# A change to a kernel

A Trainium2 kernel in raw Bass. Each change is traced through the code before it is run; then its result is given, and at the end why.

## The inputs

From the reference program:

~~~python
D_MODEL = 1024
BATCH = 1
SEQ = 512
DEPTH = 1
CHUNK = 64
POOL_GROUPS = 4
POOL_WINDOWS = (2, 4, 8, 16)
POOL_WIDTH = D_MODEL // 2
POOL_GROUP_DIM = POOL_WIDTH // POOL_GROUPS
SB_HEAD_DIM = 64
SB_HEADS = D_MODEL // 128
SB_WIDTH = SB_HEADS * SB_HEAD_DIM
SB_BLOCK = 128
MEM_LEN = 256
X_HEADS = 4
X_HEAD_DIM = D_MODEL // 16
X_WIDTH = X_HEADS * X_HEAD_DIM
N_BRANCHES = 3
D_FF = -(-8 * D_MODEL // (3 * 256)) * 256
RMS_EPS = 1e-6
IN_WIDTH = POOL_WIDTH + 3 * SB_WIDTH + X_WIDTH + N_BRANCHES * D_MODEL
DEPTH_2 = 2
N_MIXERS = 2
N_HGRN_LAYERS = (DEPTH_2 + 1) // 2
N_MLA_LAYERS = DEPTH_2 // 2
HGRN_EXPAND = 128
HGRN_HEADS = D_MODEL // HGRN_EXPAND
HGRN_VDIM = D_MODEL // HGRN_HEADS
HGRN_CHUNK = 64
MLA_HEADS = D_MODEL // 128
MLA_NOPE = 128
MLA_ROPE = 64
MLA_QK_HEAD = MLA_NOPE + MLA_ROPE
MLA_V_HEAD = 128
MLA_Q_LORA = D_MODEL // 4
MLA_KV_LORA = D_MODEL // 4
ROPE_THETA = 10000.0
Q_BLOCK = 128
D_FF_2 = 2816
FFN_CONV = 3
_drawn_inputs = setup_inputs
def setup_inputs(seed=0):
    out = dict(first_inputs(seed))
    for name, value in second_inputs(seed + 1).items():
        if name != "x":
            out[name + "_2"] = value
    return out
def setup_inputs(seed=0):
    import zlib
    import numpy as np
    out = dict(_drawn_inputs(seed))
    spreads = {}
    factors = {'pool_scale': 3.601,
     'norm_mem': 8.0,
     'norm_mix_post': 3.002,
     'norm_ffn_pre': 2.834,
     'norm_ffn_post': 4.221,
     'norm_mix_2': 5.392,
     'norm_ffn_2': 4.335,
     'hgrn_out_norm_2': 7.423,
     'mla_q_a_norm_2': 8.0,
     'mla_kv_a_norm_2': 8.0,
     'mla_q_norm_2': 8.0,
     'mla_k_norm_2': 8.0,
     'ffn_conv_b_2': 8.0}
    for name, (base, spread) in spreads.items():
        noise = np.random.default_rng([zlib.crc32(name.encode()), seed]).standard_normal(out[name].shape)
        drawn = base * np.exp(spread * noise) if base else spread * noise
        out[name] = __import__('jax').numpy.asarray(drawn.astype(out[name].dtype))
    for name, factor in factors.items():
        out[name] = (out[name] * factor).astype(out[name].dtype)
    return out
~~~

## The kernel

This version passes the check below. Parts that the changes do not touch are left out, as marked.

~~~python
from contextlib import ExitStack
import numpy as np
import concourse.bass as bass
from concourse import mybir
P = 128
S = 512
D = 1024
KD = D // P
M = 256
FF = 2816
NFF = FF // P
GROUPS = (12, NFF - 12)
# ... lines 13 to 52 left out
    def mark(self, *event):
        self.n += 1
        assert self.table.setdefault(event, self.n) == self.n, event
        return self.sem, 1
    def at(self, *event):
        return self.sem, self.table[event] if self.counted else 0
class NoInstruction:
    def then_inc(self, sem, by):
        return self
# ... lines 62 to 71 left out
    def wait_ge(self, sem, value):
        if self.real and self.met.get(id(sem), 0) < value:
            self.met[id(sem)] = value
            self.op.wait_ge(sem, value)
# ... lines 76 to 79 left out
class Memory:
    def __init__(self, nc, ctx):
# ... lines 82 to 87 left out
        self.nh = sb("normed_high", KD * TILE, F32R)
        self.nl = sb("normed_low", KD * TILE, F32R)
# ... lines 90 to 99 left out
        self.a_bank = ctx.enter_context(nc.psum_tensor("ps_attend", [P, 4 * 512], F32))
        self.T = Signal(sem("s_tensor_done"))
        self.A = Signal(sem("s_scalar_done"))
        self.V = Signal(sem("s_vector_done"))
# ... lines 104 to 106 left out
        self.s_lo = sem("s_weights_low")
# ... lines 108 to 120 left out
    def gb(self, b, w=512, off=0):
        return self.g_bank[:, b * 512 + off:b * 512 + off + w]
    def ab(self, b, w=512, off=0):
        return self.a_bank[:, b * 512 + off:b * 512 + off + w]
    def bank(self, b, w=512):
# ... lines 126 to 152 left out
def unit_of(m, *event):
    return m.U.table[event] - 1
def high_to(m, s, u):
    while s.unit <= min(u, m.n_units - 1):
        high(m, s)
# ... lines 158 to 170 left out
def pe_tile(m, t, event, out, xh, xl, quarters=range(4)):
    base = take_unit(m, t)
    w = TILE
    for q in quarters:
        pairs = [(kb, xh[:, kb * w:(kb + 1) * w], xl[:, kb * w:(kb + 1) * w]) for kb in (2 * q, 2 * q + 1)]
        ins = products(m, t, out, base, pairs, start=q == 0, stop=q == 3)
        if q == 3:
            ins.then_inc(*m.U.mark(*event))
            t.unit += 1
# ... lines 180 to 189 left out
def pe_wide(m, t, kb, events, xh, xl, bank=None, half=()):
    bank = bank or m.gb
# ... lines 192 to 235 left out
def residual_tile(m, j):
    sl = slice(j * TILE, (j + 1) * TILE)
    return m.h[:, sl], m.nh[:, sl], m.nl[:, sl]
def low_done(m, stage, j, half):
    return (m.G if stage == "hgrn" and j >= GPSIMD_LOWS else m.V).at(*piece_event(stage, "low", j, half))
def pe_norm_start(m, t, stage, events):
    if stage == "hgrn":
        t.wait_ge(*m.A.at("ffn0out", "rstd", 1))
    for kb, half in pieces(stage):
# ... lines 245 to 247 left out
        pe_wide(m, t, kb, events, m.nh, m.nl, half=half)
# ... lines 249 to 252 left out
    elif stage != "ffn0":
# ... lines 254 to 267 left out
def act_norm_start(m, s, stage, first):
    first = unit_of(m, *first)
# ... lines 270 to 276 left out
def dve_scaled(m, v, dst, ps, scale=1.0):
    if scale == 1.0:
        return v.op.tensor_tensor(dst, ps, m.rstd[:, 0:dst.shape[1]], ALU.mult)
    return v.op.scalar_tensor_tensor(out=dst, in0=ps, scalar=scale, in1=m.rstd[:, 0:dst.shape[1]], op0=ALU.mult,
                                     op1=ALU.mult)
def pe_keep_busy(m, t, bank, widths):
    for w in widths:
        t.op.matmul(bank[:, 0:w], m.col("ones", 0, P), m.col("levels", 0, w), start=True, stop=True)
# ... lines 285 to 425 left out
    bank = pool_bank(g)
# ... lines 427 to 433 left out
    s.op.activation(dst, m.gb(pool_bank(g)), ACT.Identity, scale=m.col("pool_scale", g))\
# ... lines 435 to 443 left out
def dve_pool(m, v, g, between):
# ... lines 445 to 449 left out
    elif g:
        v.wait_ge(*m.T.at("in", "total"))
    dve_scaled(m, v, p, m.gb(pool_bank(g))).then_inc(*m.V.mark("pool", "token", g))
# ... lines 453 to 470 left out
def pe_cross(m, t):
    keys, vals, xq, prob, pt = cross_tiles(m)
    def tile(tb, half):
        bank = pool_bank(tb + 1)
# ... lines 475 to 479 left out
        pe_tile(m, t, event, m.gb(bank), m.nh, m.nl, (2 * half, 2 * half + 1))
# ... lines 481 to 492 left out
    for tb in range(TB):
# ... lines 494 to 499 left out
        else:
            t.wait_ge(*m.A.at("pool", "scaled", 1))
            pe_tile(m, t, ("stick", "k", 0), m.gb(3), m.nh, m.nl, (0,))
# ... lines 503 to 507 left out
    pe_tile(m, t, ("stick", "k", 0), m.gb(3), m.nh, m.nl, (1,))
# ... lines 509 to 518 left out
    pe_tile(m, t, ("stick", "k", 0), m.gb(3), m.nh, m.nl, (2, 3))
    pe_pool(m, t, TB - 1)
    for u in range(2):
        base = take_unit(m, t)
        for k in range(4):
# ... lines 524 to 527 left out
            elif k > 1:
# ... lines 529 to 535 left out
def act_cross(m, s):
# ... lines 537 to 545 left out
    for tb in range(TB):
# ... lines 547 to 553 left out
        if tb:
            probs(tb - 1)
            high_to(m, s, unit_of(m, "pool", tb) + SLOTS)
            act_pool(m, s, tb - 1)
    probs(TB - 1)
    high_to(m, s, unit_of(m, "stick", "q", 0) + SLOTS)
# ... lines 560 to 564 left out
    for u in range(2):
        if u:
            high_to(m, s, unit_of(m, "stick", "k", 0) + SLOTS)
# ... lines 568 to 575 left out
def dve_cross(m, v):
# ... lines 577 to 580 left out
    for j in range(2):
        v.wait_ge(*m.U.at("cross", "q", j))
        dve_scaled(m, v, xq[:, j * TILE:(j + 1) * TILE], m.gb(j)).then_inc(*m.V.mark("cross", "q", j))
# ... lines 584 to 700 left out
def pe_stick_pooled(m, t, i):
    base = take_unit(m, t)
    for half in range(2):
# ... lines 704 to 706 left out
        elif i:
# ... lines 708 to 715 left out
def pe_stick(m, t, i):
    vt = stick_tiles(m)[2]
    for n, name in enumerate(("q", "k", "v")):
        if i:
            t.wait_ge(*(m.V.at("stick", "pooled", i - 1, 0) if n == 2 else m.V.at("stick", f"gate{2 * n}", i - 1, 1)))
        elif n == 2:
# ... lines 722 to 724 left out
        pe_tile(m, t, ("stick", name, i), stick_bank(m, n, i), m.nh, m.nl)
# ... lines 726 to 732 left out
    pe_tile(m, t, ("stick", "gate0", i, 0), m.gb(0), m.nh, m.nl)
    pe_tile(m, t, ("stick", "gate2", i, 0), m.gb(1), m.nh, m.nl)
    pe_stick_suffix(m, t, i, 0)
    t.wait_ge(*m.V.at("stick", "gate0", i, 0))
    pe_tile(m, t, ("stick", "gate0", i, 1), m.gb(0), m.nh, m.nl)
    pe_stick_scores(m, t, i, 1)
    t.wait_ge(*m.V.at("stick", "gate2", i, 0))
    pe_tile(m, t, ("stick", "gate2", i, 1), m.gb(1), m.nh, m.nl)
# ... lines 741 to 764 left out
def act_stick(m, s, i):
    vtok = stick_tiles(m)[3]
    keep = [m.rstd2, m.ss[:, :]]
    first = unit_of(m, "stick", "v", i) - 2
# ... lines 769 to 807 left out
def dve_stick(m, v, i):
# ... lines 809 to 819 left out
    def gate0(half):
        v.wait_ge(*m.U.at("stick", "gate0", i, half))
        dve_scaled(m, v, keep[half], m.gb(0)).then_inc(*m.V.mark("stick", "gate0", i, half))
    def gate2(half):
        v.wait_ge(*m.U.at("stick", "gate2", i, half))
        dve_scaled(m, v, m.sq_tile(half), m.gb(1)).then_inc(*m.V.mark("stick", "gate2", i, half))
        v.wait_ge(*m.A.at("stick", "gate2", i, half))
        v.wait_ge(*m.A.at("cross", "kept", 7))
        v.op.tensor_tensor(y(half), y(half), m.sq_tile(half), ALU.mult).then_inc(*m.V.mark("stick", "gated", i, half))
# ... lines 829 to 835 left out
    for n, (name, dst) in enumerate((("q", q), ("k", k), ("v", vt))):
# ... lines 837 to 840 left out
        dve_scaled(m, v, dst, stick_bank(m, n, i), 0.125 if n == 0 else 1.0).then_inc(*m.V.mark("stick", name, i))
# ... lines 842 to 856 left out
def pe_merge(m, t):
    for j in range(0, KD, 2):
        for n in range(2):
            t.wait_ge(*(m.V.at("merge", "gate", j - 2 + n) if j else m.V.at("stick", "gate0" if n == 0 else "gate2", 3, 1)))
            pe_tile(m, t, ("merge", "gate", j + n), m.gb(n), m.nh, m.nl)
# ... lines 862 to 865 left out
        for n in range(2):
            t.wait_ge(*(m.V.at("merge", "gated", j - 2 + n) if j else m.V.at("stick", "pooled", 3, n)))
# ... lines 868 to 884 left out
def dve_merge(m, v):
    for j in range(0, KD, 2):
        for n in range(2):
# ... lines 888 to 890 left out
            dve_scaled(m, v, m.sq_tile(n), m.gb(n)).then_inc(*m.V.mark("merge", "gate", j + n))
            if j == 0 and n == 0:
                dve_stick_low_out(m, v, 3)
        for n in range(2):
# ... lines 895 to 897 left out
            v.op.tensor_tensor(m.sq_tile(n), m.sq_tile(n), m.gb(2 + n), ALU.mult)\
                .then_inc(*m.V.mark("merge", "gated", j + n))
            v.wait_ge(*m.V.at("merge", "gated", j + n))
# ... lines 901 to 907 left out
def pe_project_mix(m, t):
# ... lines 909 to 912 left out
    for j in range(WIDE, KD - 1):
        t.wait_ge(*(m.V.at("merge", "gate", 2 + j) if 3 < j < 6 else m.V.at("merge", "gated", 7 if j == 3 else 6)))
        pe_tile(m, t, ("mixed", j), mixed_bank(m, j), hi, lo)
# ... lines 916 to 955 left out
def act_project_mix(m, s):
    first = unit_of(m, "mixed", 0)
# ... lines 958 to 978 left out
    return m.bank(j) if stage == "hgrn" and j >= WIDE else m.big_tile(j)
def act_post_norm(m, s, before, stage, gain):
    late = fourth_unit(m, stage)
    for n, (j, half) in enumerate(pieces(stage)):
# ... lines 983 to 993 left out
        elif half != (0,) and j < 3:
# ... lines 995 to 1048 left out
def fourth_unit(m, stage):
    return unit_of(m, *(("ffn0", "up", 0, 0, 0) if stage == "ffn0" else ("hgrn", "f", 0))) + WIDE
def units_by_vector(m):
    return (fourth_unit(m, "ffn0"), fourth_unit(m, "hgrn") - 1, unit_of(m, "mla", "values", 1, TB - 1),
            unit_of(m, "ffn2", "projected", 2))
# ... lines 1054 to 1070 left out
def pe_down_bank_free(m, t, n, g, b):
# ... lines 1072 to 1074 left out
    elif n:
        t.wait_ge(*m.V.at(stage, "low", g, count - 2 + (b - 4) // 2))
    elif g:
# ... lines 1078 to 1080 left out
def pe_ffn(m, t, n):
    stage = f"ffn{n}"
    pe_norm_start(m, t, stage, [(stage, "up", 0, k // 2, k % 2) for k in range(WIDE)])
    for g, count in enumerate(GROUPS):
        for idx in range(count):
            for half in range(2):
# ... lines 1087 to 1091 left out
                elif idx > 1:
                    t.wait_ge(*m.V.at(stage, "scaled", g, 0 if idx == 4 and n == 0 and g == 0 else idx - 2, half))
                elif g and n == 0:
                    t.wait_ge(*m.A.at(stage, "kept", 0, b))
                elif g:
                    t.wait_ge(*m.V.at(stage, "residual", 0, b))
                out = ffn_bank(m, n, g, idx, half)
                if n == 0 and g == 0 and (idx, half) == (2, 0):
                    pe_tile(m, t, (stage, "up", g, idx, half), out, m.nh, m.nl, (0, 1, 2))
                    pe_norm_total(m, t, stage)
                    pe_tile(m, t, (stage, "up", g, idx, half), out, m.nh, m.nl, (3,))
                else:
                    pe_tile(m, t, (stage, "up", g, idx, half), out, m.nh, m.nl)
# ... lines 1105 to 1139 left out
def act_ffn(m, s, n):
# ... lines 1141 to 1145 left out
    for g, count in enumerate(GROUPS):
        s.tables(SILU)
        for idx in range(count):
            for half in range(2):
                y, c = ffn_y(m, n, idx, half), 22 * half + tile0 + idx
                s.wait_ge(*m.V.at(stage, "scaled", g, idx, half))
                if n:
                    if idx > 1:
                        s.wait_ge(*(m.V.at(stage, "low", g, idx - 2) if half else m.A.at(stage, "silu", g, idx - 2)))
                    elif g:
# ... lines 1156 to 1158 left out
                high_to(m, s, unit_of(m, stage, "up", g, idx, half) + SLOTS)
# ... lines 1160 to 1169 left out
        last = unit_of(m, stage, "out", g, KD - 1)
        if n == 1 and g == 0:
            high_to(m, s, last - 3)
            act_rope(m, s)
        high_to(m, s, last + (SLOTS - 1 if n else SLOTS - 2))
        for j in range(KD):
# ... lines 1176 to 1178 left out
            elif n == 0 and j < KD - 1:
                s.wait_ge(*m.V.at(stage, "kept", g, j))
                act_square(m, s, stage + "out", j, branch_tile(m, "hgrn", j))
            elif n == 0:
# ... lines 1183 to 1187 left out
            elif n == 1 and g:
# ... lines 1189 to 1195 left out
def dve_ffn(m, v, n):
# ... lines 1197 to 1201 left out
    for g, count in enumerate(GROUPS):
        for idx in range(count):
# ... lines 1204 to 1206 left out
            for half in range(2):
                y, u, c = ffn_y(m, n, idx, half), m.sq_tile(half), 22 * half + tile0 + idx
                v.wait_ge(*m.U.at(stage, "up", g, idx, half))
                dve_scaled(m, v, u if n else y, ffn_bank(m, n, g, idx, half))\
# ... lines 1211 to 1227 left out
        for j in range(KD):
            f, (h, _, _) = m.big_tile(j), residual_tile(m, j)
            if n == 0 and g:
                out = branch_tile(m, "hgrn", j)
# ... lines 1232 to 1239 left out
            elif n == 1 and g:
                dve_residual(m, v, "mla", j, m.bank(j), ffn_out(m, stage, g, j), "g_mix2_1")
            elif n:
# ... lines 1243 to 1257 left out
def pe_post_ffn(m, t):
    t.wait_ge(*m.V.at("ffn0", "kept", 1, 1))
    pe_keep_busy(m, t, m.gb(1), (512, 256))
    pe_half_total(m, t, "ffn0out", 0)
    pe_keep_busy(m, t, m.gb(1), (128,))
    pe_half_total(m, t, "ffn0out", 1)
    pe_keep_busy(m, t, m.gb(1), (512, 512, 256))
# ... lines 1265 to 1272 left out
def pe_fourth_tile(m, t, stage, tile, quarters):
    begun = quarters[0] > 0
    base = take_unit(m, t, 0 if begun else WIDE)
    pairs = [(kb, m.high_tile(tile + kb), m.high_tile(tile + 8 + kb)) for q in quarters for kb in (2 * q, 2 * q + 1)]
# ... lines 1277 to 1280 left out
def pe_project_out(m, t, stage, rest):
    for j in range(WIDE + 1, KD):
        t.wait_ge(*m.V.at(stage, "residual", j - 4))
        pe_tile(m, t, (stage, "projected", j), m.gb(j % 4), *rest)
    for j in (4, 5, 6):
        t.wait_ge(*m.V.at(stage, "residual", j))
def act_project_out(m, s, stage, gain):
    first = unit_of(m, stage, "projected", 0)
# ... lines 1289 to 1297 left out
    raw = m.col("hgrn_lb", 0, 8)
    v.op.tensor_tensor(m.small[:, 24:32], raw, raw, ALU.subtract).then_inc(*m.V.mark("bounds", "raw"))
def dve_lower_bounds(m, v):
    lb, e, oml = m.small[:, 16:24], m.small[:, 24:32], m.small[:, 32:40]
    v.wait_ge(*m.A.at("bounds", "exp"))
    v.op.reciprocal(lb, e).then_inc(*m.V.mark("bounds", "part"))
    v.wait_ge(*m.V.at("bounds", "part"))
    v.op.tensor_tensor(e, e, lb, ALU.mult).then_inc(*m.V.mark("bounds", "share"))
    v.wait_ge(*m.V.at("bounds", "share"))
    v.op.tensor_tensor(lb, e, e, ALU.subtract).then_inc(*m.V.mark("bounds", "low"))
    v.wait_ge(*m.V.at("bounds", "low"))
    v.op.tensor_scalar(oml, lb, -1.0, 1.0, ALU.mult, ALU.add).then_inc(*m.V.mark("bounds"))
def act_lower_bounds(m, s):
    e = m.small[:, 24:32]
    s.wait_ge(*m.V.at("bounds", "raw"))
    s.op.activation(e, e, ACT.Exp).then_inc(*m.A.mark("bounds", "exp"))
class Head:
    def __init__(self, m, i=0):
        t, n = m.big_tile, i % 2
        self.key, self.qs, self.pair = t(2 * n), t(2 * n + 1), t(2 * n, 2)
        self.cum, self.next_cum = t(4 + n), t(5 - n)
        self.sg, self.vt, self.vtok, self.diag, self.eg, self.kb, self.tmp, self.o, self.qf = (t(k) for k in range(6, 15))
        self.cross = m.big[:, 15 * TILE:15 * TILE + 768]
        self.k0, self.q3 = (m.big[:, 16 * TILE + 256 + n * P:16 * TILE + 256 + (n + 1) * P] for n in range(2))
        places = [t(17), m.sq_tile(0), m.sq_tile(1), m.col("w_mix", 0, S)]
        self.xs = [places[(len(LEVELS) * i + n) % 4] for n in range(len(LEVELS))]
def level_before(i, n, back):
    k = len(LEVELS) * i + n - back
    return divmod(k, len(LEVELS)) if k >= 0 else None
def blocks(ap):
    return ap.rearrange("p (c t) -> p c t", c=TB)
def segments(ap, w):
    return ap.rearrange("p (n a w) -> p n a w", a=2, w=w)
def halves(ap, w):
    a = segments(ap, w)
    return a[:, :, 0, :], a[:, :, 1, :]
def left_and_right(pair, w):
    return bass.AP(pair.tensor, pair.offset, [list(pair.ap[0]), [2 * w, S // (2 * w)], [TILE + w, 2], [1, w]])
def level_bank(n):
    return 0 if n % 2 else 3
def out_bank(m, i):
# ... lines 1339 to 1344 stand in the diff
    bank = out_bank(m, i)
    if i < KD - 1:
        t.wait_ge(*m.V.at("hgrn", "q", i + 1))
    t.wait_ge(*m.A.at("hgrn", "vtok", i))
    t.wait_ge(*m.A.at("hgrn", "cross", i))
    t.wait_ge(*m.V.at("hgrn", "kept", i, LAST))
    for c in range(TB):
        t.op.matmul(bank[:, c * P:(c + 1) * P], x.vtok[:, c * P:(c + 1) * P], x.diag[:, c * P:(c + 1) * P], start=c == 0,
                    stop=False, skip_group_check=True)
    for c, a, b in ((0, 0, 384), (1, 384, 640), (2, 640, 768)):
        ins = t.op.matmul(bank[:, (c + 1) * P:(c + 1) * P + b - a], x.vtok[:, c * P:(c + 1) * P], x.cross[:, a:b], start=False,
                          stop=c == 2, skip_group_check=True)
    ins.then_inc(*m.T.mark("hgrn", "out", i))
def head_squares(m):
    return m.high_tile(16), m.high_tile(17), m.high_tile(18)[:, 0:P]
def pe_finish(m, t, i):
    hi, lo, ones = head_squares(m)
    if i:
        t.wait_ge(*m.A.at("hgrn", "cross", i))
    if i == KD - 1:
        t.wait_ge(*m.A.at("hgrn", "head_square", i))
        pe_sum_over_partitions(m, t, ("hgrn", "total", i), m.ab(1), m.ss[:, :])
    else:
        t.wait_ge(*m.A.at("hgrn", "ones"))
        t.wait_ge(*m.V.at("hgrn", "square_low", i))
        pe_split_sum(m, t, ("hgrn", "total", i), m.ab(1), ones, (hi, lo))
def pe_pairs(m, t, left, right, event, bank, w):
    n = max(w, 32)
    for c in range(0, S, P):
        for o in range(0, P, n if w < 32 else 2 * n):
            rows = slice(c + o, c + o + n)
            cols = rows if w < 32 else slice(c + o + n, c + o + 2 * n)
            ins = t.op.matmul(m.ab(bank)[o:o + n, cols], left[:, rows], right[:, cols], start=c == 0, stop=c == S - P,
                              skip_group_check=True)
    ins.then_inc(*m.T.mark(*event))
def pe_level(m, t, i, n):
    x = Head(m, i).xs[n]
    t.wait_ge(*m.V.at("hgrn", "factors", i, n))
    if n > 1:
        t.wait_ge(*m.V.at("hgrn", "kept", i, n - 2))
    elif n:
        t.wait_ge(*m.V.at("hgrn", "kept_own", i))
    elif not i:
        t.wait_ge(*m.A.at("hgrn", "rstd"))
    pe_pairs(m, t, x, x, ("hgrn", "pairs", i, n), level_bank(n), LEVELS[n])
def pe_across(m, t, i):
    x = Head(m, i)
    t.wait_ge(*m.V.at("hgrn", "across", i))
    if i == 0:
        t.wait_ge(*m.V.at("hgrn", "f", 1))
    else:
        t.wait_ge(*m.A.at("hgrn", "head_rstd", i - 1))
    kb, qf = x.kb, x.qf
    for kk, qq, out, first in ((kb[:, 0:P], qf[:, P:2 * P], 0, 1), (x.k0, qf[:, 2 * P:3 * P], 128, 0),
                               (x.k0, x.q3, 256, 0), (kb[:, P:2 * P], qf[:, 2 * P:3 * P], 384, 0),
                               (kb[:, P:2 * P], x.q3, 512, 1), (kb[:, 2 * P:3 * P], qf[:, 3 * P:4 * P], 640, 0)):
        ins = t.op.matmul(m.ab(1, P, out), kk, qq, start=bool(first), stop=False, skip_group_check=True)
    ins.then_inc(*m.T.mark("hgrn", "cross", i))
# ... lines 1403 to 1433 stand in the diff
        pe_level(m, t, i, 1)
        q_tile((0, 1))
        pe_level(m, t, i, 2)
        q_tile((2, 3))
        pe_across(m, t, i)
        v_tile((0,))
# ... lines 1440 to 1479 stand in the diff
        t.wait_ge(*m.A.at("hgrn", "o", KD - 2))
        t.wait_ge(*m.A.at("hgrn", "vtok", KD - 1))
    pe_wide(m, t, kb, [("ffn1", "projected", j) for j in range(WIDE)], m.bigr[:, 0:8 * TILE], m.bigr[:, 8 * TILE:16 * TILE])
def pe_recurrence(m, t):
    pe_norm_start(m, t, "hgrn", [("hgrn", "f", 0), ("hgrn", "q", 0), ("hgrn", "v", 0)])
    for i in range(KD):
        pe_head(m, t, i)
    pe_attend(m, t, KD - 1)
    pe_project_step(m, t, 5)
    pe_finish(m, t, KD - 1)
    pe_project_step(m, t, 6)
    t.wait_ge(*m.V.at("hgrn", "g", KD - 1))
    pe_fourth_tile(m, t, "ffn1", 0, (0, 1))
    pe_project_step(m, t, 7)
    pe_fourth_tile(m, t, "ffn1", 0, (2, 3))
    pe_project_out(m, t, "ffn1", (m.bigr[:, 0:8 * TILE], m.bigr[:, 8 * TILE:16 * TILE]))
def act_attend(m, s, i):
    x = Head(m, i)
    s.wait_ge(*m.T.at("hgrn", "out", i))
    if i:
        s.wait_ge(*m.T.at("hgrn", "total", i - 1))
        s.wait_ge(*m.V.at("hgrn", "low_out", i - 1))
    s.op.activation(m.ss[:, :], out_bank(m, i), ACT.Square).then_inc(*m.A.mark("hgrn", "head_square", i))
    s.op.activation(x.o, out_bank(m, i), ACT.Copy).then_inc(*m.A.mark("hgrn", "o", i))
    if i < KD - 1:
        s.wait_ge(*m.A.at("hgrn", "head_square", i))
        s.op.activation(head_squares(m)[0], m.ss[:, :], ACT.Copy).then_inc(*m.A.mark("hgrn", "square_high", i))
def act_head_rstd(m, s, i):
    s.tables(LOGEXP)
    s.wait_ge(*m.T.at("hgrn", "total", i))
    if i:
        s.wait_ge(*m.V.at("hgrn", "normed", i - 1))
    act_rstd(m, s, ("hgrn", "head_rstd", i), m.rstd2, m.ab(1), P)
def act_high_out(m, s, i):
    s.wait_ge(*m.V.at("hgrn", "gated", i))
    s.op.activation(m.high_tile(i), Head(m).o, ACT.Copy).then_inc(*m.A.mark("hgrn", "high_out", i))
def act_decays(m, s, i, n):
    x = Head(m, i).xs[n]
    s.wait_ge(*m.V.at("hgrn", "distances", i, n))
    s.op.activation(x, x, ACT.Exp).then_inc(*m.A.mark("hgrn", "decays", i, n))
def act_sigmoid(m, s, i):
    tmp = Head(m).tmp
    s.tables(LOGEXP)
    s.wait_ge(*m.V.at("hgrn", "f", i))
    s.op.activation(tmp, tmp, ACT.Exp, scale=-1.0).then_inc(*m.A.mark("hgrn", "f_exp", i))
    s.wait_ge(*m.A.at("hgrn", "f_exp", i))
    s.op.activation(tmp, tmp, ACT.Ln, bias=m.col("one")).then_inc(*m.A.mark("hgrn", "f_ln", i))
    s.wait_ge(*m.A.at("hgrn", "f_ln", i))
    s.op.activation(tmp, tmp, ACT.Exp, scale=-1.0).then_inc(*m.A.mark("hgrn", "f", i))
def act_log(m, s, i):
    tmp = Head(m).tmp
    s.tables(LOGEXP)
    s.wait_ge(*m.V.at("hgrn", "forget", i))
    s.op.activation(tmp, tmp, ACT.Ln).then_inc(*m.A.mark("hgrn", "log", i))
def act_silu(m, s, what, i, tile):
    s.tables(SILU)
    s.wait_ge(*m.V.at("hgrn", what, i))
    s.op.activation(tile, tile, ACT.Silu).then_inc(*m.A.mark("hgrn", what, i))
# ... lines 1538 to 1544 stand in the diff
        act_attend(m, s, i - 1)
        s.wait_ge(*m.T.at("hgrn", "cross", i - 1))
    s.tables(LOGEXP)
    s.wait_ge(*m.V.at("hgrn", "cum", i))
    s.op.activation(x.eg, x.cum, ACT.Exp).then_inc(*m.A.mark("hgrn", "eg", i))
    act_decays(m, s, i, 2)
    high_to(m, s, u + (2 if i else 3))
    for c in range(TB):
        sl = slice(c * P, (c + 1) * P)
        ins = s.op.activation(x.kb[:, sl], x.cum[:, sl], ACT.Exp, scale=-1.0, bias=x.cum[:, sl.stop - 1:sl.stop])
    ins.then_inc(*m.A.mark("hgrn", "to_end", i))
    act_decays(m, s, i, 3)
    s.wait_ge(*m.T.at("hgrn", "vtok", i))
# ... lines 1558 to 1570 stand in the diff
    s.tables(LOGEXP)
    act_decays(m, s, i, 5)
    if i:
        act_high_out(m, s, i - 1)
    act_decays(m, s, i, 6)
    s.wait_ge(*m.T.at("hgrn", "cross", i))
    s.op.activation(x.cross, m.ab(1, 768), ACT.Copy).then_inc(*m.A.mark("hgrn", "cross", i))
    if last:
# ... lines 1579 to 1585 stand in the diff
    act_norm_start(m, s, "hgrn", ("hgrn", "f", 0))
    s.op.activation(head_squares(m)[2], m.col("ones", 0, P), ACT.Copy).then_inc(*m.A.mark("hgrn", "ones"))
    act_sigmoid(m, s, 0)
    high_to(m, s, unit_of(m, "hgrn", "g", 0) + 3)
    act_log(m, s, 0)
    act_silu(m, s, "q", 0, x.qs)
    s.tables(LOGEXP)
    act_decays(m, s, 0, 0)
    act_decays(m, s, 0, 1)
    for i in range(KD):
        act_head(m, s, i)
    act_silu(m, s, "g", KD - 1, x.sg)
    act_attend(m, s, KD - 1)
    act_head_rstd(m, s, KD - 1)
    act_high_out(m, s, KD - 1)
    act_project_out(m, s, "ffn1", "g_ffn2_0")
def dve_distances(m, v, i, n):
    x, w = Head(m, i), LEVELS[n]
    (g0, g1), (x0, x1) = halves(x.cum, w), halves(x.xs[n], w)
    mid = g0[:, :, w - 1:w].broadcast_to([P, S // (2 * w), w])
    before = level_before(i, n, 4)
    if before:
        v.wait_ge(*m.T.at("hgrn", "pairs", *before))
    v.op.tensor_tensor(x0, mid, g0, ALU.subtract)
    v.op.tensor_tensor(x1, g1, mid, ALU.subtract).then_inc(*m.V.mark("hgrn", "distances", i, n))
def dve_factors(m, v, i, n):
    x, w = Head(m, i), LEVELS[n]
    v.wait_ge(*m.A.at("hgrn", "decays", i, n))
    if n == 0:
        v.wait_ge(*m.A.at("hgrn", "q", i))
    xs = segments(x.xs[n], w)
    v.op.tensor_tensor(xs, xs, left_and_right(x.pair, w), ALU.mult).then_inc(*m.V.mark("hgrn", "factors", i, n))
def dve_level_there(m, v, i, n):
    v.wait_ge(*m.T.at("hgrn", "pairs", i, n))
    v.wait_ge(*(m.V.at("hgrn", "kept", i, n - 1) if n else m.V.at("hgrn", "kept_own", i)))
def dve_keep_level(m, v, i, n):
    w, pairs = LEVELS[n], P // (2 * LEVELS[n])
    mask = halves(m.col("levels", n * P, P), w)[1].bitcast(U32)
    mask = mask.broadcast_to([P, TB, w]) if pairs == 1 else mask.unsqueeze(1).broadcast_to([P, TB, pairs, w])
    part = lambda ap: blocks(ap).rearrange("p c (n a w) -> p c n a w", a=2, w=w)[:, :, :, 1, :]
    v.op.copy_predicated(part(Head(m).diag), mask, part(m.ab(level_bank(n)))).then_inc(*m.V.mark("hgrn", "kept", i, n))
def dve_wait_only(m, v):
    v.op.tensor_copy(m.small[:, 48:49], m.small[:, 16:17])
def dve_forget(m, v, i):
    x = Head(m, i)
    v.wait_ge(*m.A.at("hgrn", "f", i))
    v.op.tensor_scalar(x.tmp, x.tmp, m.small[:, 32 + i:33 + i], m.small[:, 16 + i:17 + i], ALU.mult, ALU.add)\
        .then_inc(*m.V.mark("hgrn", "bounded", i))
    v.wait_ge(*m.V.at("hgrn", "bounded", i))
    if i > 1:
        v.wait_ge(*m.T.at("hgrn", "own", i - 2))
    v.op.tensor_scalar(x.key, x.tmp, -1.0, 1.0, ALU.mult, ALU.add).then_inc(*m.V.mark("hgrn", "key", i))
    v.op.tensor_scalar(x.tmp, x.tmp, 2.0 ** -63, None, ALU.max).then_inc(*m.V.mark("hgrn", "forget", i))
def dve_cum(m, v, i):
    x = Head(m, i)
    v.wait_ge(*m.A.at("hgrn", "log", i))
    if i > 1:
        v.wait_ge(*m.A.at("hgrn", "to_end", i - 2))
    v.op.tensor_tensor_scan(x.cum, m.col("scan_keep", 0, S), x.tmp, 0.0, ALU.mult, ALU.add)\
        .then_inc(*m.V.mark("hgrn", "cum", i))
    v.wait_ge(*m.V.at("hgrn", "cum", i))
def dve_f(m, v, i):
    v.wait_ge(*m.U.at("hgrn", "f", i))
    if i:
        v.wait_ge(*m.V.at("hgrn", "cum", i - 1))
    dve_scaled(m, v, Head(m).tmp, f_bank(m, i)).then_inc(*m.V.mark("hgrn", "f", i))
def dve_q(m, v, i):
    v.wait_ge(*m.U.at("hgrn", "q", i))
    if i > 1:
        v.wait_ge(*m.T.at("hgrn", "own", i - 2))
    dve_scaled(m, v, Head(m, i).qs, m.gb(1)).then_inc(*m.V.mark("hgrn", "q", i))
def dve_v(m, v, i):
    v.wait_ge(*m.U.at("hgrn", "v", i))
    if i:
        v.wait_ge(*m.T.at("hgrn", "vtok", i - 1))
    dve_scaled(m, v, Head(m).vt, m.gb(2)).then_inc(*m.V.mark("hgrn", "v", i))
def dve_g(m, v, i):
# ... lines 1663 to 1669 stand in the diff
    v.op.scalar_tensor_tensor(out=x.o, in0=x.o, scalar=m.col("g_hgrn_out"), in1=m.rstd2, op0=ALU.mult, op1=ALU.mult)\
        .then_inc(*m.V.mark("hgrn", "normed", i))
def dve_gated(m, v, i):
    x = Head(m)
    v.wait_ge(*m.V.at("hgrn", "normed", i))
    v.wait_ge(*m.A.at("hgrn", "g", i))
    v.op.tensor_tensor(x.o, x.o, x.sg, ALU.mult).then_inc(*m.V.mark("hgrn", "gated", i))
def dve_low_out(m, v, i):
    v.wait_ge(*m.A.at("hgrn", "high_out", i))
    v.op.tensor_tensor(m.high_tile(i + 8), Head(m).o, m.high_tile(i).bitcast(F32), ALU.subtract)\
        .then_inc(*m.V.mark("hgrn", "low_out", i))
def dve_across(m, v, i):
    x = Head(m, i)
    v.wait_ge(*m.A.at("hgrn", "eg", i))
    v.op.tensor_tensor(x.qf, x.qs, x.eg, ALU.mult).then_inc(*m.V.mark("hgrn", "qf", i))
    v.wait_ge(*m.A.at("hgrn", "to_end", i))
    v.op.tensor_tensor(x.kb, x.kb, x.key, ALU.mult).then_inc(*m.V.mark("hgrn", "decayed", i))
    v.wait_ge(*m.V.at("hgrn", "decayed", i))
    v.op.tensor_scalar(x.k0, x.kb[:, 0:P], x.eg[:, 2 * P - 1:2 * P], None, ALU.mult)
    v.op.tensor_scalar(x.q3, x.qf[:, 3 * P:4 * P], x.eg[:, 3 * P - 1:3 * P], None, ALU.mult)\
        .then_inc(*m.V.mark("hgrn", "across", i))
def dve_head_square_low(m, v, i):
    hi, lo, _ = head_squares(m)
    v.wait_ge(*m.A.at("hgrn", "square_high", i))
    if i:
        v.wait_ge(*m.T.at("hgrn", "total", i - 1))
    v.op.tensor_tensor(lo, m.ss[:, :], hi.bitcast(F32), ALU.subtract).then_inc(*m.V.mark("hgrn", "square_low", i))
def dve_head(m, v, i):
    x = Head(m, i)
    last = i == KD - 1
    dve_factors(m, v, i, 0)
    if i:
        dve_v(m, v, i)
    dve_factors(m, v, i, 1)
    dve_distances(m, v, i, 2)
    v.wait_ge(*m.T.at("hgrn", "own", i))
    v.wait_ge(*(m.T.at("hgrn", "out", i - 1) if i else m.V.at("hgrn", "cleared")))
    dve_wait_only(m, v)
    mask = m.col("ident", 0, P).bitcast(U32).unsqueeze(1).broadcast_to([P, TB, P])
    v.op.copy_predicated(blocks(x.diag), mask, blocks(m.ab(0))).then_inc(*m.V.mark("hgrn", "kept_own", i))
    dve_level_there(m, v, i, 0)
    dve_distances(m, v, i, 3)
    dve_keep_level(m, v, i, 0)
    if i:
        dve_head_square_low(m, v, i - 1)
    dve_factors(m, v, i, 2)
    dve_across(m, v, i)
    dve_level_there(m, v, i, 1)
    if not last:
        dve_f(m, v, i + 1)
    else:
        dve_wait_only(m, v)
    dve_keep_level(m, v, i, 1)
    if i == 0:
        dve_distances(m, v, i, 4)
        dve_factors(m, v, i, 3)
        dve_forget(m, v, i + 1)
        dve_level_there(m, v, i, 2)
        dve_q(m, v, i + 1)
        dve_keep_level(m, v, i, 2)
        dve_distances(m, v, i, 5)
        dve_factors(m, v, i, 4)
        dve_level_there(m, v, i, 3)
        dve_cum(m, v, i + 1)
        dve_keep_level(m, v, i, 3)
        dve_distances(m, v, i, 6)
        dve_level_there(m, v, i, 4)
        dve_factors(m, v, i, 5)
        dve_keep_level(m, v, i, 4)
        dve_factors(m, v, i, 6)
        dve_g(m, v, i)
        dve_level_there(m, v, i, 5)
        dve_distances(m, v, i + 1, 0)
        dve_keep_level(m, v, i, 5)
        dve_level_there(m, v, i, 6)
        dve_distances(m, v, i + 1, 1)
        dve_keep_level(m, v, i, 6)
        return
    dve_level_there(m, v, i, 2)
    dve_distances(m, v, i, 4)
    dve_keep_level(m, v, i, 2)
    dve_factors(m, v, i, 3)
    if not last:
        dve_forget(m, v, i + 1)
    dve_normed(m, v, i - 1)
    if not last:
        dve_q(m, v, i + 1)
    dve_distances(m, v, i, 5)
    dve_factors(m, v, i, 4)
    if not last:
        dve_cum(m, v, i + 1)
    dve_gated(m, v, i - 1)
    dve_distances(m, v, i, 6)
    dve_level_there(m, v, i, 3)
    dve_factors(m, v, i, 5)
    dve_keep_level(m, v, i, 3)
    dve_level_there(m, v, i, 4)
    dve_low_out(m, v, i - 1)
    dve_keep_level(m, v, i, 4)
    dve_factors(m, v, i, 6)
    dve_g(m, v, i)
    if not last:
        dve_distances(m, v, i + 1, 0)
    dve_level_there(m, v, i, 5)
    dve_wait_only(m, v)
    dve_keep_level(m, v, i, 5)
    dve_level_there(m, v, i, 6)
    if not last:
        dve_distances(m, v, i + 1, 1)
    else:
        dve_wait_only(m, v)
    dve_keep_level(m, v, i, 6)
def dve_recurrence(m, v):
    v.wait_ge(*m.A.at("hgrn", "rstd"))
    dve_f(m, v, 0)
    dve_q(m, v, 0)
    dve_v(m, v, 0)
    v.op.memset(Head(m).diag, 0.0).then_inc(*m.V.mark("hgrn", "cleared"))
    v.wait_ge(*m.V.at("bounds"))
    dve_forget(m, v, 0)
    dve_cum(m, v, 0)
    dve_distances(m, v, 0, 0)
    dve_distances(m, v, 0, 1)
    for i in range(KD):
        dve_head(m, v, i)
    dve_normed(m, v, KD - 1)
    dve_gated(m, v, KD - 1)
    dve_low_out(m, v, KD - 1)
    dve_project_out(m, v, "ffn1", "g_ffn2_0")
def act_rope(m, s):
    table, ang = m.big_tile(18), m.big_tile(16)
    s.tables(TRIG)
    s.wait_ge(*m.V.at("rope", "angle"))
    s.op.activation(table, ang, ACT.Sin, scale=m.col("rope_scale")).then_inc(*m.A.mark("rope", "sine"))
def dve_rope(m, v):
    table, ang, k = m.big_tile(18), m.big_tile(16), m.big_tile(17)
    cos = table[R64, :]
    two_pi = 2 * np.pi
    c1 = float(np.float32(6.28125))
    c2 = float(np.float32(np.round((two_pi - c1) * 2 ** 21) / 2 ** 21))
    c3 = float(np.float32(two_pi - c1 - c2))
    magic, lim = 12582912.0, 3.1415925
    v.wait_ge(m.s_pos, 16)
    v.op.tensor_copy(ang, table.bitcast(I32)).then_inc(*m.V.mark("rope", "position"))
    v.wait_ge(*m.V.at("rope", "position"))
    v.op.tensor_scalar(ang, ang, m.col("inv_freq"), None, ALU.mult).then_inc(*m.V.mark("rope", "turn"))
# ... lines 1816 to 1833 left out
class Latent:
    def __init__(self, m, h=0):
# ... lines 1836 to 1838 left out
        parts = lambda k: (m.nh[:, k * TILE:(k + 1) * TILE], m.nl[:, k * TILE:(k + 1) * TILE])
        self.q_parts, self.k_parts, self.kr_parts = parts(1 + h % 2), parts(5), parts(6)
        self.r_stack = m.nh[:, (3 + h % 2) * TILE:(4 + h % 2) * TILE]
# ... lines 1842 to 1851 left out
        self.ident, self.mask = m.nl[:, 0:P], m.nl[:, P:2 * P]
# ... lines 1853 to 1855 left out
def pe_latent(m, t):
# ... lines 1857 to 1861 left out
    pe_tile(m, t, ("mla", "in", 3), m.gb(3), m.nh, m.nl, (0, 1))
    total(1, 1, x.squares[0])
    pe_tile(m, t, ("mla", "in", 3), m.gb(3), m.nh, m.nl, (2, 3))
    pe_tile(m, t, ("mla", "in", 4), m.ab(0), m.nh, m.nl, (0, 1))
    total(3, 2, x.squares[2])
    pe_tile(m, t, ("mla", "in", 4), m.ab(0), m.nh, m.nl, (2, 3))
def act_latent_rstd(m, s, j, out, bank):
    s.wait_ge(*m.T.at("mla", "total_in", j))
    s.op.activation(out, m.ab(bank), ACT.Ln, bias=m.col("eps2"), scale=1.0 / 256).then_inc(*m.A.mark("mla", "ln_in", j))
    s.wait_ge(*m.A.at("mla", "ln_in", j))
    s.op.activation(out, out, ACT.Exp, scale=-0.5).then_inc(*m.A.mark("mla", "rstd_in", j))
def act_latent(m, s):
    x = Latent(m)
    first = unit_of(m, "mla", "in", 0)
# ... lines 1876 to 1902 left out
def dve_latent(m, v):
# ... lines 1904 to 1936 left out
    dve_scaled(m, v, x.kr, m.ab(0)).then_inc(*m.V.mark("mla", "kr"))
# ... lines 1938 to 1969 left out
def act_front(m, s, h):
    x = Latent(m, h)
    for name in front_order(h):
# ... lines 1973 to 1977 left out
        elif name == "q":
# ... lines 1979 to 2068 left out
def pe_values(m, t, half, blocks):
    x = Latent(m)
    base = take_unit(m, t)
    for tb in blocks:
        bank = m.ab(tb)
        if half:
            t.wait_ge(*m.A.at("mla", "values", half - 1, tb))
        elif tb == 0:
            t.wait_ge(*m.V.at("mla", "kr"))
        elif tb < 3:
# ... lines 2079 to 2192 left out
        products(m, t, m.gb(b), take_unit(m, t, b), [(0, m.high_tile(8), m.high_tile(16))], stop=False)
# ... lines 2194 to 2227 left out
def act_heads(m, s):
    act_front(m, s, 0)
    act_key_rope(m, s)
    high_to(m, s, unit_of(m, "mla", "values", 0, TB - 1) + 3)
# ... lines 2232 to 2236 left out
    high_to(m, s, unit_of(m, "mla", "values", 1, TB - 1))
    act_front(m, s, 1)
    high_to(m, s, unit_of(m, "mla", "values", 1, TB - 1) + 2)
# ... lines 2240 to 2243 left out
    projected = unit_of(m, "ffn2", "projected", 0)
    for h in range(KD):
        if h + 2 < KD:
            high_to(m, s, unit_of(m, "mla", "front", "r", h + 2))
# ... lines 2248 to 2267 left out
    high_to(m, s, unit_of(m, "ffn2", "projected", 2) + 3)
    act_project_out(m, s, "ffn2", "g_ffn2_1")
def dve_heads(m, v):
# ... lines 2271 to 2278 left out
    dve_unit_low(m, v, unit_of(m, "mla", "values", 1, TB - 1))
# ... lines 2280 to 2282 left out
    for h in range(KD):
# ... lines 2284 to 2286 left out
        if h == KD - 2:
            dve_unit_low(m, v, unit_of(m, "ffn2", "projected", 2))
# ... lines 2289 to 2376 left out
def sync_program(m, q):
    q.op.dma_start(m.par[:, 0:FIRST_COLS], m.dram_par[:, 0:FIRST_COLS]).then_inc(m.s_gains, 16)
    for u in range(m.n_units):
# ... lines 2380 to 2384 left out
        elif u == 2:
# ... lines 2386 to 2393 left out
                sl = slice(2 * k * TILE, 2 * (k + 1) * TILE)
                q.op.dma_start(m.h[:, sl], m.dram_x[:, sl]).then_inc(m.s_x[k], 16)
        if u == SLOTS + WIDE + 2:
            q.op.dma_start(m.par[:, FIRST_COLS:NCOL], m.dram_par[:, FIRST_COLS:NCOL]).then_inc(m.s_par, 16)
            q.op.dma_start(m.big_tile(18).bitcast(I32), m.dram_pos).then_inc(m.s_pos, 16)
    for j in range(KD):
        sl = slice(j * TILE, (j + 1) * TILE)
        q.wait_ge(*m.V.at("ffn2", "residual", 1, j))
        q.op.dma_start(m.dram_out[:, sl], m.h[:, sl]).then_inc(m.s_out, 16)
    q.wait_ge(m.s_out, 16 * KD)
def weight_units(w):
    full, short = [], []
    def tile(mat, c, width=P):
        x = mat[:, c:c + width].reshape(-1, P, width).transpose(1, 0, 2)
        return np.pad(x, ((0, 0), (0, 0), (0, P - width))) if width < P else x
    def ffn(w_in, w_down):
        t0 = 0
        for n in GROUPS:
            for j in range(t0, t0 + n):
                full.extend((tile(w_in, j * P), tile(w_in, FF + j * P)))
            for j in range(t0, t0 + n):
                full.append(w_down[j * P:(j + 1) * P].reshape(P, KD, P))
            t0 += n
    w_in, gates = w["w_in"][0], 2304
    full += [tile(w["w_mem_kv"][0], j * P) for j in range(4)]
    full += [tile(w_in, 2048 + j * P) for j in range(2)]
    full += [tile(w_in, j * P) for j in range(4)]
    qkv = [[tile(w_in, 512 * (n + 1) + i * P) for n in range(3)] for i in range(4)]
    full += qkv[0][:2]
    for u in range(2):
        full.append(np.concatenate([tile(w["w_x_o"][0], (4 * u + k) * P) for k in range(4)], axis=1))
    for i in range(4):
        full += qkv[i] if i else qkv[i][2:]
        for j in (2 * i, 2 * i + 1):
            full += [tile(w_in, gates + b * D + j * P) for b in (0, 2)]
        full.append(np.concatenate([tile(w["w_pool_o"][0], j * P) for j in (2 * i, 2 * i + 1)], axis=1))
    for j in range(0, KD, 2):
        full += [tile(w_in, gates + D + k * P) for k in (j, j + 1)]
        full.append(np.concatenate([tile(w["w_sb_o"][0], k * P) for k in (j, j + 1)], axis=1))
    full += [tile(w["w_out"][0], j * P) for j in range(KD)]
# ... lines 2434 to 2443 stand in the diff
    mla = w["mla_w_in_2"][0]
    full += [tile(mla, j * P) for j in range(4)] + [rope(mla, 4 * P)]
    before = len(full)
    q, kv = w["mla_w_q_up_2"][0], w["mla_w_kv_up_2"][0]
    for h in range(KD):
        units = {"q": tile(q, h * MLA_SIZE), "r": rope(q, h * MLA_SIZE + P), "k": tile(kv, h * 2 * P)}
        short += [units[name] for name in front_order(h)]
    values = kv.reshape(-1, KD, 2, P)[:, :, 1].reshape(-1, D)
    full += [tile(values, half * 4 * P, 4 * P) for half in range(2)]
    full += [tile(w["mla_w_out_2"][0], j * P) for j in range(KD)]
    ffn(w["ffn_w_up_2"][1], w["ffn_w_down_2"][1])
    return full, short, before
def packed(parts, width):
    out = np.empty((len(parts), P, width), np.float32)
    for n, x in enumerate(parts):
        out[n] = x.reshape(P, width)
    return out
def parameters(w):
    par = np.zeros((P, NCOL), np.float32)
    def vec(name, v):
        v = np.asarray(v).reshape(-1)
        n = -(-v.size // P)
        par[:, COL[name]:COL[name] + n] = np.pad(v, (0, n * P - v.size)).reshape(n, P).T
    for name, key in (("g_mix_pre", "norm_mix_pre"), ("g_mem", "norm_mem"), ("pool_scale", "pool_scale"),
                      ("g_mix_post", "norm_mix_post"), ("g_ffn_pre", "norm_ffn_pre"), ("g_ffn_post", "norm_ffn_post"),
                      ("hgrn_lb", "hgrn_lower_bounds_2"), ("g_hgrn_out", "hgrn_out_norm_2"),
                      ("g_qa", "mla_q_a_norm_2"), ("g_kva", "mla_kv_a_norm_2"), ("g_q", "mla_q_norm_2"),
                      ("g_k", "mla_k_norm_2")):
        vec(name, w[key])
    for n in range(2):
        vec(f"g_mix2_{n}", w["norm_mix_2"][n])
        vec(f"g_ffn2_{n}", w["norm_ffn_2"][n])
        vec(f"conv_w{n}", w["ffn_conv_w_2"][n])
        vec(f"conv_b{n}", w["ffn_conv_b_2"][n])
    def mat(name, x):
        par[:x.shape[0], COL[name]:COL[name] + x.shape[1]] = x
    mat("w_mix", w["w_pool_mix"][0].transpose(1, 0, 2).reshape(P, 4 * P))
    r, c = np.arange(P)[:, None], np.arange(P)[None, :]
    mat("ident", r == c)
    mat("ones", np.ones((P, P)))
# ... lines 2484 to 2499 left out
    mat("eps2", np.full((P, 1), EPS * EPS))
    mat("eps192", np.full((P, 1), MLA_SIZE * EPS))
    mat("eps", np.full((P, 1), EPS))
# ... lines 2503 to 2510 left out
        m.n_units, m.before = n_full + N_SHORT, before
# ... lines 2512 to 2539 left out
def kernel(**inputs):
# ... lines 2541 to 2543 left out
    full, short, before = weight_units(w)
    arrays = {
# ... lines 2546 to 2549 left out
        "weights_full": packed(full, UNIT),
# ... lines 2551 to 2553 left out
    build(nc, len(full), before)
# ... lines 2555 to 2557 left out
~~~

## The check

Each version is built for the chip and then run in the instruction-level simulator with its race detector on. The run must end, and the outputs must be finite and agree with the reference within bounds. A version can fail by a data race, a semaphore race, a deadlock, NaN or inf, wrong values, a read of memory that it has not written, or a refusal by the build. The simulator fills memory that was never written with NaN and refuses most reads of bytes that still belong to an earlier tile.

## Change 1, to the kernel above

~~~diff
--- before.py
+++ after.py
@@ -1339,6 +1339,8 @@
     return m.gb(1) if i < KD - 1 else m.ab(3)
 def f_bank(m, i):
     return m.ab(2) if i == 1 else m.gb(0)
+def gate_bank(m, i):
+    return m.gb(3) if i < KD - 1 else m.ab(2)
 LAST = len(LEVELS) - 1
 def pe_attend(m, t, i):
     x = Head(m, i)
@@ -1403,31 +1405,31 @@
 def pe_head(m, t, i):
     x = Head(m, i)
     last = i == KD - 1
-    def f_tile():
-        if i:
-            t.wait_ge(*m.V.at("hgrn", "f", i))
-        pe_tile(m, t, ("hgrn", "f", i + 1), f_bank(m, i + 1), m.nh, m.nl)
+    def f_tile(n, quarters):
+        if n > 1:
+            t.wait_ge(*m.V.at("hgrn", "f", n - 1 if n > 2 else 0))
+        pe_tile(m, t, ("hgrn", "f", n), f_bank(m, n), m.nh, m.nl, quarters)
     def q_tile(quarters):
         t.wait_ge(*(m.A.at("hgrn", "o", i - 1) if i else m.V.at("hgrn", "q", 0)))
         pe_tile(m, t, ("hgrn", "q", i + 1), m.gb(1), m.nh, m.nl, quarters)
-    def g_tile(quarters):
-        if i:
-            t.wait_ge(*m.V.at("hgrn", "g", i - 1))
-        pe_tile(m, t, ("hgrn", "g", i), m.gb(3), m.nh, m.nl, quarters)
+    def g_tile(n, quarters):
+        if n == KD - 1:
+            t.wait_ge(*m.V.at("hgrn", "f", 1))
+        elif n:
+            t.wait_ge(*m.V.at("hgrn", "g", n - 1))
+        pe_tile(m, t, ("hgrn", "g", n), gate_bank(m, n), m.nh, m.nl, quarters)
     def v_tile(quarters):
         t.wait_ge(*m.A.at("hgrn", "vtok", i))
         pe_tile(m, t, ("hgrn", "v", i + 1), m.gb(2), m.nh, m.nl, quarters)
     if i:
         pe_attend(m, t, i - 1)
     else:
-        g_tile(range(4))
-        f_tile()
+        g_tile(0, range(4))
+        f_tile(1, range(4))
     t.wait_ge(*m.V.at("hgrn", "key", i))
     t.wait_ge(*m.A.at("hgrn", "q", i))
     pe_pairs(m, t, x.key, x.qs, ("hgrn", "own", i), 0, 0)
     pe_level(m, t, i, 0)
-    if i and not last:
-        f_tile()
     t.wait_ge(*m.V.at("hgrn", "v", i))
     pe_to_tokens(m, t, ("hgrn", "vtok", i), m.gb(2), x.vt, TB)
     if i == 0:
@@ -1440,40 +1442,47 @@
         pe_level(m, t, i, 3)
         v_tile((1,))
         pe_level(m, t, i, 4)
-        v_tile((2,))
-        pe_keep_busy(m, t, m.gb(0), (512, 512))
+        v_tile((2, 3))
+        f_tile(2, (0,))
         pe_level(m, t, i, 5)
-        v_tile((3,))
+        f_tile(2, (1,))
         pe_level(m, t, i, 6)
-        pe_keep_busy(m, t, m.gb(0), (512, 512, 512))
+        f_tile(2, (2, 3))
         return
     if last:
-        g_tile(range(4))
+        g_tile(i, (2, 3))
+        pe_project_step(m, t, 0)
+    else:
+        q_tile(range(4))
     pe_level(m, t, i, 1)
     pe_level(m, t, i, 2)
     pe_finish(m, t, i - 1)
     if last:
-        pe_project_step(m, t, 0)
         pe_project_step(m, t, 1)
     else:
-        q_tile(range(4))
+        g_tile(i, range(4))
     pe_across(m, t, i)
-    if not last:
-        g_tile((0, 1))
+    if last:
+        pe_project_step(m, t, 2)
+    else:
+        v_tile((0, 1))
     pe_level(m, t, i, 3)
     pe_level(m, t, i, 4)
     if last:
-        pe_project_step(m, t, 2)
         pe_project_step(m, t, 3)
+    elif i + 2 < KD:
+        v_tile((2, 3))
+        f_tile(i + 2, (0, 1))
     else:
-        g_tile((2, 3))
-        v_tile((0, 1))
+        v_tile((2, 3))
     pe_level(m, t, i, 5)
     pe_level(m, t, i, 6)
     if last:
         pe_project_step(m, t, 4)
+    elif i + 2 < KD:
+        f_tile(i + 2, (2, 3))
     else:
-        v_tile((2, 3))
+        g_tile(i + 1, (0, 1))
 def pe_project_step(m, t, kb):
     t.wait_ge(*m.V.at("hgrn", "low_out", kb))
     if kb == 0:
@@ -1538,7 +1547,7 @@
 def act_head(m, s, i):
     x = Head(m, i)
     last = i == KD - 1
-    u = unit_of(m, "hgrn", "g", i) - (2 if 0 < i < KD - 1 else 0)
+    u = unit_of(m, "hgrn", *(("q", i + 1) if 0 < i < KD - 1 else ("g", i)))
     if last:
         high_to(m, s, u + WIDE)
     if i:
@@ -1558,13 +1567,13 @@
     s.op.activation(x.vtok, m.gb(2), ACT.Copy).then_inc(*m.A.mark("hgrn", "vtok", i))
     if not last:
         act_sigmoid(m, s, i + 1)
-    high_to(m, s, u + 3)
+    high_to(m, s, u + (3 if i else 4))
     act_decays(m, s, i, 4)
     if i:
         act_head_rstd(m, s, i - 1)
     if not last:
         act_log(m, s, i + 1)
-        high_to(m, s, u + 4)
+        high_to(m, s, u + (4 if i else 5))
         act_silu(m, s, "q", i + 1, Head(m, i + 1).qs)
     if i:
         act_silu(m, s, "g", i - 1, x.sg)
@@ -1579,7 +1588,7 @@
         high_to(m, s, u + WIDE + 1)
         return
     act_decays(m, s, i + 1, 0)
-    high_to(m, s, u + 5)
+    high_to(m, s, u + (5 if i else 6))
     act_decays(m, s, i + 1, 1)
 def act_recurrence(m, s):
     x = Head(m)
@@ -1663,7 +1672,7 @@
     v.wait_ge(*m.U.at("hgrn", "g", i))
     if i:
         v.wait_ge(*m.V.at("hgrn", "gated", i - 1))
-    dve_scaled(m, v, Head(m).sg, m.gb(3)).then_inc(*m.V.mark("hgrn", "g", i))
+    dve_scaled(m, v, Head(m).sg, gate_bank(m, i)).then_inc(*m.V.mark("hgrn", "g", i))
 def dve_normed(m, v, i):
     x = Head(m)
     v.wait_ge(*m.A.at("hgrn", "head_rstd", i))
@@ -2434,10 +2443,9 @@
     ffn(w["w_ffn_in"][0], w["w_ffn_out"][0])
     hgrn = w["hgrn_w_in_2"][0]
     q, f, v, g = ([tile(hgrn, part * D + h * P) for h in range(KD)] for part in range(4))
-    full += [f[0], q[0], v[0], g[0], f[1], q[1], v[1]]
+    full += [f[0], q[0], v[0], g[0], f[1], q[1], v[1], f[2]]
     for h in range(1, KD - 1):
-        full += [f[h + 1], q[h + 1], g[h], v[h + 1]]
-    full.append(g[KD - 1])
+        full += [q[h + 1], g[h], v[h + 1], f[h + 2] if h + 2 < KD else g[KD - 1]]
     full += [tile(w["hgrn_w_out_2"][0], j * P) for j in range(KD)]
     ffn(w["ffn_w_up_2"][0], w["ffn_w_down_2"][0])
     rope = lambda mat, c: tile(np.concatenate([mat[:, c:c + 64], mat[:, c + 32:c + 64], mat[:, c:c + 32]], axis=1), 0)
~~~

### Trace

1. Hunks in order.
 - `gate_bank` is added: `gb(3)` for heads 0 to 6, `ab(2)` for head 7.
 - `pe_head`: `f_tile` and `g_tile` take a head number and quarters. Their waits are rewritten, f two heads ahead is started, both `pe_keep_busy` calls go, q/g/v tiles and project steps move, and g of head 7 begins at the end of head 6. Banks `gb(0..3)`, `ab(2)`.
 - `act_head`: the base `u` and the `high_to` targets change (weight slots, Scalar's conversions).
 - `dve_g` reads `gate_bank(m, i)`.
 - `weight_units`: the hgrn units are reordered.

2. Do weight order and Tensor order agree? The list is now f0 q0 v0 g0 f1 q1 v1 f2, then for h=1 q2 g1 v2 f3, for h=3 q4 g3 v4 f5, and for h=6 q7 g6 v7 g7. The count is 8 + 24 = 32; before it was 7 + 24 + 1 = 32. Tensor takes f0 q0 v0 in `pe_norm_start`, then in head 0 g0, f1, q1, v1, f2. Head 1 takes q2, g1, v2, f3. Head 6 takes q7, g6, v7 and quarters 0,1 of g7; head 7 takes quarters 2,3. `t.unit += 1` happens only at q == 3, so a split tile keeps its unit. Every tile finishes before the next begins, v(2,3) before f(0,1) included. The orders match.

3. Can Scalar's conversions deadlock? For i=0, u = g0, so u+4 = f2, u+5 = q2 and u+6 = g1. For i=1, u = q2: u+2 = v2, u+3 = f3, u+4 = q3, u+5 = g2. For i=6, u+3 = g7. Each unit is converted ahead of its Tensor use. The value of SLOTS and the body of `high` are left out, so the slot reuse cannot be numbered completely; with four slots, q3 would need q2's slot, and q2 is issued early in head 1. No printed cycle appears.

4. Is `gb(0)` safe for f two heads ahead? `f_tile(2, ...)` waits for `V f 0`, the last read of `gb(0)`; f1 lay in `ab(2)`. `f_tile(3)` in head 1 waits for `V f 2`, marked by `dve_f(2)` in `dve_head(1)` after level 1 is there. Level 1 is issued before `f_tile(3)`, so no cycle. In head 5, `f_tile(7)` waits for `V f 6`. `pe_project_step(0)` writes `gb(0)` in head 7. `own` of head 7 waited for `V key 7`, after `V f 7` through Scalar's sigmoid, so f7 has been read. This closes.

5. Do the moved q, g, v tiles keep their guards? q for i=1 waits for `A o 0`, the last read of `gb(1)` by `act_attend(0)`. `act_attend(0)` waits for `T out 0`, issued by `pe_attend` at the head's start. g1 waits for `V g 0`; v2 waits for `A vtok 1`. Each guard travels inside its closure.

6. Can the earlier project step in head 7 block? It waits for `A o 6` and `A vtok 7`. Scalar reaches vtok 7 after decays 2 and 3. Those need distances 2 and 3, and `dve_distances(7, 3)` follows only `level_there(7, 0)`, whose pairs Tensor has issued already. Level 1 is not needed, so this closes.

7. Who else uses `ab(2)`? `ab(b, w, off)` is columns `b*512+off` onward. `pe_across` writes `m.ab(1, P, out)` with out = 0, 128, 256, 384, 512, 640. Outputs 512 and 640 give flat columns 1024 to 1279, which are columns 0 to 255 of `ab(2)`. Scalar reads `m.ab(1, 768)`, flat 512 to 1279, into `x.cross`. The cross product therefore occupies half of `ab(2)` in every head. For f1 this was covered: in head 0 `pe_across` waits for `V f 1`.

8. Is g7's first write ordered after Scalar's read of cross 6? `g_tile(7, (0, 1))` takes the branch `n == KD - 1` and waits only for `V f 1`, met since head 0. Tensor's preceding waits are those of `pe_level(6, 6)`: `V factors 6,6` and `V kept 6,4`. The factors wait for `A decays 6,6`. In `act_head(6)` the sequence is `act_decays(m, s, i, 6)`, then the wait for `T cross 6`, then `activation(x.cross, m.ab(1, 768), ACT.Copy)` marking `A cross 6`. The decays mark precedes the copy and says nothing of its completion.

9. Could another wait cover it? `kept 6,4` is Vector's and follows `low_out 5`, itself after `high_out 5`, which Scalar issues before decays 6. The unit g7 is u+3 with u = q7; `high_to(m, s, u + 3)` stands before `act_decays(m, s, i, 4)`, so its conversion also precedes the copy. The first Tensor wait for `A cross 6` is in `pe_attend(6)`, at the start of head 7, after quarters 0 and 1. The printed lines leave Scalar's read of `ab(2)` columns 0 to 255 and Tensor's `start=True` write of all 512 columns unordered. The Trainium skill's PSUM page states that two engines on one bank and quadrant at once raise a collision and that the hardware does not arbitrate.

10. Does g7 survive until its reader? `pe_across(7)` waits for `V across 7` and `A head_rstd 6`, not for `V g 7`. `dve_g(7)` stands after `level_there(7, 3)` and `(7, 4)`, which Tensor issues after `pe_across(7)`. So cross 7 overwrites columns 0 to 255 of `ab(2)`, beginning with the `start` at out 512, before `sg` is read. The gate of head 7 would hold cross products in half its tokens: finite wrong values on every schedule.

11. Weighing. Steps 2 to 6 close apart from the slot count. Step 8's unordered pair comes first, at the end of head 6, and a race detector that follows semaphores needs no unlucky timing to see it. The wrong gate of step 10 is certain but comes later and shows only in the output comparison. The forecast is a data race on `ab(2)`, with wrong values as the fallback if the detector misses it.

Verdict before the run: it fails with a data race (chance of passing: 3 in 100).

### Result

The version failed with a data race.

~~~text
PsumBankConflict: PSUM bank conflict (core 0): PE WRITE(ps_attend) and the earlier Activation READ(ps_attend) both use PSUM bank 6, partitions 0-31, and nothing orders them: the earlier instruction is Activation instruction #656 and engine PE is only synchronized with Activation instructions through #655.
Prior Instruction I-3165 : ACT Activation wait:S[s_tensor_done]>=158 out=[dt.float32@scratch_set+7680:[[10240, 128], [1, 768]]] in=[dt.float32@ps_attend_set+512:[[2048, 128], [1, 768]], 0, 1, 0] func=ActivationFunctionType.Copy  update:S[s_scalar_done]++1
Current Instruction I-13095 :  PE Matmult wait:S[s_weights_low]>=162 out=[dt.float32@ps_attend_set+1024:[[2048, 128], [1, 512]]] in=[dt.float32r@normed_high_set:[[4096, 128], [1, 512]], dt.float32r@weights_high_set+1024:[[4096, 128], [1, 128]]] start_tensor_calc=True stop_tensor_calc=False tile_size=(128, 128) tile_position=(0, 0) 
~~~

## Trying a fix

Step 8 found it: bank 6 is `ab(2)`; Activation #656, the cross copy, is unordered with g7's Matmult, since PE knows Activation through #655. A wait on `A cross 6` would leave step 10's overwrite. `gb(3)`, guarded by `V g 6`, cures both.

~~~diff
--- before.py
+++ after.py
@@ -1341,5 +1341,5 @@
     return m.ab(2) if i == 1 else m.gb(0)
 def gate_bank(m, i):
-    return m.gb(3) if i < KD - 1 else m.ab(2)
+    return m.gb(3)
 LAST = len(LEVELS) - 1
 def pe_attend(m, t, i):
@@ -1414,7 +1414,5 @@
         pe_tile(m, t, ("hgrn", "q", i + 1), m.gb(1), m.nh, m.nl, quarters)
     def g_tile(n, quarters):
-        if n == KD - 1:
-            t.wait_ge(*m.V.at("hgrn", "f", 1))
-        elif n:
+        if n:
             t.wait_ge(*m.V.at("hgrn", "g", n - 1))
         pe_tile(m, t, ("hgrn", "g", n), gate_bank(m, n), m.nh, m.nl, quarters)
~~~

`dve_g(6)` precedes `level_there(6, 5)`, and both level 6 and g6 are issued before g7, so the new wait closes no cycle. Nothing printed in head 7 touches `gb(3)` until `pe_recurrence` has waited for `V g 7`; the early project steps appear to use `gb(0)` to `gb(2)`. The unit order and g7's early start stay. The remaining risk is a hidden fault in head 7's left-out lines or its moved project steps, which the first run never reached. Chance of passing: 85 in 100.

The patched version passed the check.

The pass confirms that `gb(3)` behind `V g 6` serves head 7's gate; the patched version was not run on a chip. It cures the fault, since gate and cross product no longer share a bank, and gives up the gate's second bank: g7's start now follows `dve_g(6)`. The forecast's "Nothing printed in head 7 touches `gb(3)`" is false: `g_tile(i, (2, 3))` writes it and `dve_g(7)` reads it.

## Why change 1 failed

The deciding rule is the message's and the PSUM page's: two engines' accesses to one bank and quadrant need an order. Before the change the gate of head 7 lay in `gb(3)`, behind `V g 6`. Of the f, q, v and g tiles only f of head 1 lay in `ab(2)`, and `pe_across(0)` waits for its read. The page states that colliding reads mostly get wrong data, so a chip is exposed too.

The trace in hindsight. The forecast of the change was right, by the real cause; step 8 decided it, on the overlap from step 7.

Step 6 says `dve_distances(7, 3)` "follows only `level_there(7, 0)`". It also follows the waits for `T own 7` and `T out 6`, both issued by Tensor before project step 0, so its result stands.

The fault of step 10, cross 7 over 256 of 512 gate columns, follows from the code but was not run to its output. Step 11's "shows only in the output comparison" misses a second unordered pair in head 7: `dve_g(7)` would read `ab(2)` with nothing to order it against Scalar's `m.ab(1, 768)` copy of cross 7, and the page counts reads against reads as collisions too. The patched version lacks both faults: the gate is in `gb(3)`, and `pe_recurrence` waits for `V g 7` before the fourth tile.

Step 3 rested on left-out slot code. The result confirms step 9: the weight wait did not order the pair.

To carry over. When a tile is moved to another PSUM bank, list every access to that bank, also those that start in the bank before it, such as `m.ab(1, 768)` reaching `ab(2)`. Check that the tile's write is ordered after the other engines' earlier accesses, and that the next write into the bank is ordered after the tile's own reader.
